# A change to a kernel

A Trainium2 kernel in Tile for eight cores. Each change is traced through the code before it is run; then its result is given, and at the end why.

## The inputs

From the reference program:

~~~python
D_MODEL = 2048
BATCH = 1
SEQ = 256
DEPTH = 2
BLOCK_Q = 128
RMS_EPS = 1e-6
ROPE_THETA = 10000.0
MASK_VALUE = -1e30
DA_HEADS = 8
DA_QK_DIM = 128
DA_V_DIM = 2 * DA_QK_DIM
DA_WIDTH = DA_HEADS * DA_V_DIM
LAMBDA_STD = 0.1
SB_HEADS = 16
SB_HEAD_DIM = 128
SB_WIDTH = SB_HEADS * SB_HEAD_DIM
SEGMENT_SIZES = (
    2 * DA_HEADS * DA_QK_DIM,
    2 * DA_HEADS * DA_QK_DIM,
    DA_WIDTH,
    DA_WIDTH,
    SB_WIDTH,
    SB_WIDTH,
    SB_WIDTH,
    SB_WIDTH,
    D_MODEL,
    D_MODEL,
)
IN_COLS = sum(SEGMENT_SIZES)
kernel_name = "hybrid_diffattn_stickbreaking_gated"
_drawn_inputs = setup_float32
def setup_float32(seed: int = 0) -> dict:
    key = jax.random.key(0)
    ks = jax.random.split(key, 13)
    f32 = jnp.float32
    x = jax.random.normal(ks[0], (BATCH, SEQ, D_MODEL), f32)
    norm_gain = 1.0 + 0.02 * jax.random.normal(ks[1], (DEPTH, D_MODEL), f32)
    w_in = jax.random.normal(ks[2], (DEPTH, D_MODEL, IN_COLS), f32) * D_MODEL ** -0.5
    qk_q_gain = 1.0 + 0.02 * jax.random.normal(ks[3], (DEPTH, DA_QK_DIM), f32)
    qk_k_gain = 1.0 + 0.02 * jax.random.normal(ks[4], (DEPTH, DA_QK_DIM), f32)
    lambda_q1 = LAMBDA_STD * jax.random.normal(ks[5], (DEPTH, DA_QK_DIM), f32)
    lambda_k1 = LAMBDA_STD * jax.random.normal(ks[6], (DEPTH, DA_QK_DIM), f32)
    lambda_q2 = LAMBDA_STD * jax.random.normal(ks[7], (DEPTH, DA_QK_DIM), f32)
    lambda_k2 = LAMBDA_STD * jax.random.normal(ks[8], (DEPTH, DA_QK_DIM), f32)
    subln_gain = 1.0 + 0.02 * jax.random.normal(ks[9], (DEPTH, DA_V_DIM), f32)
    w_branch_a = jax.random.normal(ks[10], (DEPTH, DA_WIDTH, D_MODEL), f32) * DA_WIDTH ** -0.5
    w_branch_b = jax.random.normal(ks[11], (DEPTH, SB_WIDTH, D_MODEL), f32) * SB_WIDTH ** -0.5
    w_out = jax.random.normal(ks[12], (DEPTH, D_MODEL, D_MODEL), f32) * D_MODEL ** -0.5
    return {"x": x, "norm_gain": norm_gain, "w_in": w_in,
            "qk_q_gain": qk_q_gain, "qk_k_gain": qk_k_gain,
            "lambda_q1": lambda_q1, "lambda_k1": lambda_k1,
            "lambda_q2": lambda_q2, "lambda_k2": lambda_k2,
            "subln_gain": subln_gain, "w_branch_a": w_branch_a,
            "w_branch_b": w_branch_b, "w_out": w_out}
def setup_float32(seed=0):
    import zlib
    import numpy as np
    out = dict(_drawn_inputs(seed))
    spreads = {}
    factors = {'norm_gain': 3.514,
     'qk_q_gain': 8.0,
     'qk_k_gain': 8.0,
     'lambda_k2': 7.793,
     'subln_gain': 8.0}
    for name, (base, spread) in spreads.items():
        noise = np.random.default_rng([zlib.crc32(name.encode()), seed]).standard_normal(out[name].shape)
        drawn = base * np.exp(spread * noise) if base else spread * noise
        out[name] = __import__('jax').numpy.asarray(drawn.astype(out[name].dtype))
    for name, factor in factors.items():
        out[name] = (out[name] * factor).astype(out[name].dtype)
    return out
def setup_inputs():
    return {k: jnp.asarray(v).astype(jnp.bfloat16) for k, v in setup_float32(0).items()}
~~~

## The kernel

This version passes the check below. Parts that the changes do not touch are left out, as marked.

~~~python
import math
import ml_dtypes
import numpy as np
import concourse.bass as bass
from concourse import mybir
F32 = mybir.dt.float32
F32R = mybir.dt.float32r
F16 = mybir.dt.float16
BF = mybir.dt.bfloat16
I32 = mybir.dt.int32
AF = mybir.ActivationFunctionType
OP = mybir.AluOpType
# ... lines 13 to 21 left out
NEG = -1e30
# ... lines 23 to 26 left out
        "w_branch_a": (None, None, c),
        "w_branch_b": (None, None, c),
        "w_out": (None, None, c),
    }
def _tables():
# ... lines 32 to 40 stand in the diff
    causal = np.where(i[None, :] <= i[:, None], 0.0, NEG).astype(np.float32)
# ... lines 42 to 50 stand in the diff
    f32c, bfc = _consts()
    const_np = nc.inline_tensor(f32c, name="const_mats")
    const_bf = nc.inline_tensor(bfc, name="const_bf")
    nc.scalar.preload_act_table_set("natural_log_exp_and_others")
    from contextlib import ExitStack
    with ExitStack() as st:
        one = st.enter_context(tc.tile_pool(name="one", bufs=1))
        wp = st.enter_context(tc.tile_pool(name="wp", bufs=16))
        tp2 = st.enter_context(tc.tile_pool(name="tp2", bufs=6))
        w32p = st.enter_context(tc.tile_pool(name="w32p", bufs=4))
        wk = st.enter_context(tc.tile_pool(name="wk", bufs=1))
        wk2 = st.enter_context(tc.tile_pool(name="wk2", bufs=2))
        sm = st.enter_context(tc.tile_pool(name="sm", bufs=4))
        ps = st.enter_context(tc.tile_pool(name="ps", bufs=1, space=bass.MemoryType.PSUM))
        def ptile(tag, shape=(128, 512), dt=F32, bufs=2):
            return ps.tile(list(shape), dt, tag=tag, name=tag, bufs=bufs)
        hg16 = [one.tile([128, 8, 256], F16, name=f"hg16_{b}") for b in range(2)]
        hg32 = [one.tile([128, 8, 257], F32R, name=f"hg32_{b}") for b in range(2)]
        gua = [one.tile([128, 8, 256], F16, name=f"gua{b}") for b in range(2)]
        gub = [one.tile([128, 8, 256], F16, name=f"gub{b}") for b in range(2)]
        gy = [one.tile([128, 8, 256], F16, name=f"gy{b}") for b in range(2)]
        gx = [t[:].bitcast(BF) for t in gua]
        G = [list(range(8))]
        NS = 4 * 3 + 4 + 2 + 2
        shared = [t[:] for grp in (hg16, hg32, gua, gub, gy) for t in grp]
        cc = st.enter_context(tc.collective(replica_groups=G, shared_outs=shared, sems=NS))
        st.enter_context(tc.manual_schedule(engines={PE, SP, POOL}))
        sems = list(cc.sems)
        def bcast(dst, src):
            s = sems.pop(0)
# ... lines 81 to 106 stand in the diff
            )
            nc.sync.dma_start(grow2[2:6, :], ins["subln_gain"].rearrange("l (j p) -> (l j) p", p=128))
            for i, name in enumerate(("lambda_q1", "lambda_q2", "lambda_k1", "lambda_k2")):
                nc.sync.dma_start(grow2[6 + 2 * i : 8 + 2 * i, :], ins[name][:, :])
            nc.sync.dma_start(
                xo_in[:], ins["x"][0][:, bass.ds(pid * 256, 256)].rearrange("(b p) n -> p b n", p=128)
            )
        def seg_load(l, a, b2, nm, gate):
            tiles = []
            for i in range(4):
                t = wp.tile([128, 4, 512], BF, tag="w", name=f"w{nm}{l}_{i}")
# ... lines 118 to 129 left out
        W = [{}, {}]
        def load(l, nm, gate=False):
            if nm in SEG:
                W[l][nm] = seg_load(l, *SEG[nm], nm, gate)
                return
            W[l][nm] = []
            if nm == "ab":
                for i in range(4):
                    t = wp.tile([128, 2, 4, 256], BF, tag="w", name=f"wab{l}_{i}")
                    for j, n2 in enumerate(("w_branch_b", "w_branch_a")):
                        nc.sync.dma_start(
                            t[:, j], ins[n2][l][i * 512 : (i + 1) * 512, :].rearrange("(k p) n -> p k n", p=128)
                        )
                    W[l][nm].append(t)
            else:
                for i in range(2):
                    t = wp.tile([128, 8, 256], BF, tag="w", name=f"wo{l}_{i}")
                    for j in range(2):
                        nc.sync.dma_start(
                            t[:, j * 4 : (j + 1) * 4],
                            ins["w_out"][l][i * 1024 + j * 512 : i * 1024 + (j + 1) * 512, :].rearrange(
                                "(k p) n -> p k n", p=128
                            ),
                        )
                    W[l][nm].append(t)
        def convert0():
            W[0]["qk32"] = []
            for i in range(4):
                t = w32p.tile([128, 4, 512], F32R, tag="w32", name=f"w32_0_{i}")
                w = W[0]["qk"][i]
# ... lines 160 to 183 stand in the diff
        gown = g2T[:, 0:2]
        growf = one.tile([32, 128], F32, name="growf")
        grow2f = one.tile([14, 128], F32, name="grow2f")
        epst = one.tile([128, 1], F32, name="epst")
        nc.vector.memset(epst[:], EPS)
        xoT = [one.tile([128, 256], F32, name=f"xoT{b}") for b in range(2)]
        NR = {}
        rstd, rp, eprp, ss, diag = {}, {}, {}, {}, {}
        def prep(b):
            ss[b] = sm.tile([128, 2], F32, tag="ss0", name="ss0")
            junk = tp2.tile([128, 256], BF, tag="t2k", name="junk")
            nc.scalar.activation(junk[:, 0:256], xt[b][:, 0:256], AF.Square, accum_out=ss[b][:, 0:1])
            v = sm.tile([128, 1], F32, tag="v0", name="v0")
            nc.vector.tensor_scalar(v[:], ss[b][:, 0:1], 1.0 / 256, EPS, OP.mult, OP.add)
            nc.scalar.activation(v[:], v[:], AF.Ln)
            rs = sm.tile([128, 1], F32, tag="rs0", name="rs0")
            nc.scalar.activation(rs[:], v[:], AF.Exp, scale=-0.5)
            r = one.tile([128, 1], F32, name=f"rp{b}")
# ... lines 202 to 212 stand in the diff
            for i in idx:
                tp = ptile("tr")
                for k in range(4):
                    kk = i * 4 + k
                    nc.tensor.matmul(
# ... lines 218 to 231 stand in the diff
            nc.scalar.activation(junkl[:, 0:1792], xt[b][:, 256:2048], AF.Square, accum_out=ss[b][:, 1:2])
            e = one.tile([128, 1], F32, name=f"eprp{b}")
            nc.vector.tensor_scalar(e[:], r[:], r[:], EPS, OP.mult, OP.mult)
            eprp[b] = e
            sv = sm.tile([128, 1], F32, tag="sv", name="sv")
            nc.vector.tensor_tensor(sv[:], ss[b][:, 0:1], ss[b][:, 1:2], OP.add)
            nc.vector.tensor_scalar(sv[:], sv[:], r[:], r[:], OP.mult, OP.mult)
            nc.vector.tensor_scalar(sv[:], sv[:], 1.0 / 2048, e[:], OP.mult, OP.add)
            nc.scalar.activation(sv[:], sv[:], AF.Ln)
            rd = one.tile([128, 1], F32, name=f"rstd0_{b}")
            nc.scalar.activation(rd[:], sv[:], AF.Exp, scale=-0.5)
            rstd[0, b] = rd
        def rows(l, b):
# ... lines 245 to 267 stand in the diff
                li = 0.8 - 0.6 * math.exp(-0.3 * l)
                nlam[l] = one.tile([128, 1], F32, name=f"nlam{l}")
                nc.vector.tensor_tensor(nlam[l][:], le[:, 2 + l : 3 + l], le[:, l : l + 1], OP.subtract)
                nc.vector.tensor_scalar(nlam[l][:], nlam[l][:], li, None, OP.subtract)
                nsg[l] = one.tile([128, 2], F32, name=f"nsg{l}")
                nc.vector.tensor_scalar(nsg[l][:], g2T[:, 2 + 2 * l : 4 + 2 * l], li - 1.0, None, OP.mult)
        def own_x():
            for b in range(2):
                tp = ptile("tr")
                for j in range(2):
                    nc.tensor.matmul(
                        tp[:, j * 128 : (j + 1) * 128], xo_in[:, b, j * 128 : (j + 1) * 128], idb, start=True, stop=True
                    )
                nc.vector.tensor_copy(xoT[b][:], tp[:, 0:256])
        CT, ST, nsg, nlam = {}, {}, {}, {}
        def tables(l):
# ... lines 284 to 305 stand in the diff
                        start=(k == 0 and g == 0), stop=(k == 15 and g == 3), skip_group_check=True,
                    )
            return p
        KT, SKT, V = {}, {}, {}
        for l in range(2):
            KT[l] = wk.tile([128, 2, 256], F32, tag="KT", name="KT")
            SKT[l] = wk.tile([128, 2, 256], F16, tag="SKT", name="SKT")
            V[l] = wk.tile([128, 2, 512], F16, tag="V", name="V")
        class Blk:
# ... lines 315 to 321 stand in the diff
                for i in range(4):
                    for t in blks:
# ... lines 324 to 329 stand in the diff
            def R(s):
                l, b = s.l, s.b
                sred = sm.tile([128, 1], F32, tag="sred", name="sred")
                nc.vector.tensor_reduce(
                    sred[:], hg32[b][:, :, 256:257].bitcast(F32).rearrange("p r o -> p (r o)"), AX.X, OP.add
                )
                nc.vector.tensor_scalar(sred[:], sred[:], -1.0 / 2048, eprp[b][:], OP.mult, OP.add)
                nc.scalar.activation(sred[:], sred[:], AF.Ln)
                rd = one.tile([128, 1], F32, name=f"rstd1_{b}")
                nc.scalar.activation(rd[:], sred[:], AF.Exp, scale=-0.5)
                rstd[l, b] = rd
                rows(l, b)
            def QP(s):
# ... lines 343 to 357 left out
                qn = tp2.tile([128, 4, 128], F32, tag="t2k", name="qn")
# ... lines 359 to 362 left out
                ta = tp2.tile([128, 4, 128], F32, tag="t2k", name="ta")
                tb = tp2.tile([128, 4, 128], F32, tag="t2k", name="tb")
                def v4(t):
                    return t[:].rearrange("p (i m) d -> p i m d", i=2)
                ct, sn = CT[l, b], ST[l, b]
                nc.vector.tensor_tensor(
                    v4(ta), v4(qn), ct[:].unsqueeze(2).to_broadcast([128, 2, 2, 128]), OP.mult
                )
                for lo, ro in ((0, 64), (64, 0)):
                    nc.vector.tensor_tensor(
                        v4(tb)[:, :, :, lo : lo + 64], v4(qn)[:, :, :, ro : ro + 64],
                        sn[:, :, lo : lo + 64].unsqueeze(2).to_broadcast([128, 2, 2, 64]), OP.mult,
                    )
                nc.vector.tensor_tensor(ta[:], ta[:], tb[:], OP.add)
                s.qr = ta
# ... lines 378 to 384 stand in the diff
            def DS(s):
                l, b, N, kT = s.l, s.b, s.nk * 128, KT[s.l]
                sc = ptile("sc")
                scv = sc[:, 0 : 2 * N].rearrange("p (m k) -> p m k", m=2)
                for m in range(2):
                    nc.tensor.matmul(scv[:, m, :], s.qT[:, m, :], kT[:, m, 0:N], start=(m == 0), stop=False,
                                     skip_group_check=True)
                    nc.tensor.matmul(scv[:, m, b * 128 : N], idb, mcaus, start=False, stop=(m == 1),
                                     skip_group_check=True)
                mx = sm.tile([128, 2], F32, tag="mx", name="mx")
                nc.vector.tensor_reduce(mx[:], scv, AX.X, OP.max, negate=True)
                pr = tp2.tile([128, 2, 256], F32, tag="t2k", name="pr")
# ... lines 397 to 401 left out
                rc = sm.tile([128, 2], F32, tag="rc", name="rc")
                nc.vector.reciprocal(rc[:], s2[:])
                nc.vector.tensor_scalar(pr[:, 1, 0:N], pr[:, 1, 0:N], rc[:, 1:2], nlam[l][:], OP.mult, OP.mult)
                s.a16 = wk2.tile([128, 256], F16, tag="a16", name="a16")
                nc.vector.scalar_tensor_tensor(
                    s.a16[:, 0:N], pr[:, 0, 0:N], rc[:, 0:1], pr[:, 1, 0:N], OP.mult, OP.add
                )
            def AT(s):
                N = s.nk * 128
                tp = ptile("tr", (128, 512), F16)
                for kt in range(s.nk):
# ... lines 413 to 420 stand in the diff
                s.sqT = wk2.tile([128, 2, 128], F16, tag="sqT", name="sqT")
                nc.vector.scalar_tensor_tensor(
                    s.sqT[:], p[:, 0:256].rearrange("p (m t) -> p m t", m=2), -SCALE, nr, OP.mult, OP.mult
                )
                nc.vector.scalar_tensor_tensor(
                    SKT[s.l][:, :, s.tok], p[:, 256:512].rearrange("p (m t) -> p m t", m=2), -1.0, nr, OP.mult, OP.mult
                )
            def SS(s):
                b, nk, N, skT = s.b, s.nk, s.nk * 128, SKT[s.l]
                s.sc = sc = ptile("sc")
                scv = sc[:, 0 : 2 * N].rearrange("p (h k q) -> p h k q", h=2, k=nk)
                for h in range(2):
                    for kt in range(nk):
                        diag = kt == b
                        nc.tensor.matmul(
                            scv[:, h, kt], skT[:, h, kt * 128 : (kt + 1) * 128], s.sqT[:, h, :],
                            start=(h == 0 and kt == 0), stop=False, skip_group_check=True,
                        )
                        if diag:
                            nc.tensor.matmul(scv[:, h, kt], idb, mstrict, start=False, stop=(h == 1),
                                             skip_group_check=True)
                zc = tp2.tile([128, 512], F32, tag="t2k", name="zc")
# ... lines 443 to 466 stand in the diff
            def OUT(s):
                nk, vv = s.nk, V[s.l]
                wv = s.wT[:, 0 : 2 * nk * 128].rearrange("p (h k q) -> p h k q", h=2, k=nk)
                s.ov = ov = ptile("ov", bufs=1)
                for h in range(2):
                    for kt in range(nk):
                        nc.tensor.matmul(
                            ov[:, 256 + h * 128 : 384 + h * 128], vv[:, kt, 256 + h * 128 : 384 + h * 128],
                            wv[:, h, kt], start=(kt == 0), stop=(kt == nk - 1),
                        )
                for j in range(2):
                    for kt in range(nk):
                        nc.tensor.matmul(
                            ov[:, j * 128 : (j + 1) * 128], vv[:, kt, j * 128 : (j + 1) * 128],
                            s.aT[:, kt * 128 : (kt + 1) * 128], start=(kt == 0), stop=(kt == nk - 1),
                        )
                s.oj = wk.tile([128, 256], F32R, tag="oj", name="oj")
                nc.scalar.activation(s.oj[:], ov[:, 0:256], AF.Square)
            def RO(s):
                tp = ptile("tr")
                for j in range(2):
                    nc.tensor.matmul(tp[:, 0:128], mean256[:], s.oj[:, j * 128 : (j + 1) * 128], start=(j == 0),
                                     stop=(j == 1))
                ro = wk.tile([128, 128], F32, tag="ro", name="ro")
                nc.scalar.activation(ro[:], tp[:, 0:128], AF.Ln, bias=epst[:])
                nc.scalar.activation(ro[:], ro[:], AF.Exp, scale=-0.5)
                s.on = wk.tile([128, 2, 128], F32, tag="on", name="on")
                nc.vector.tensor_tensor(
                    s.on[:], s.ov[:, 0:256].rearrange("p (j t) -> p j t", j=2),
                    ro[:].unsqueeze(1).to_broadcast([128, 2, 128]), OP.mult,
                )
            def sig(s, p, out):
                z = tp2.tile([128, 512], F32, tag="t2k", name="z")
                nc.vector.tensor_tensor(
                    z[:].rearrange("p (g t) -> p g t", g=4), p[:].rearrange("p (g t) -> p g t", g=4),
                    NR[s.l, s.b][:, 0:1, :].to_broadcast([128, 4, 128]), OP.mult,
                )
                nc.vector.tensor_scalar(out[:], z[:], 40.0, None, OP.min)
                nc.scalar.activation(out[:], out[:], AF.Exp)
# ... lines 506 to 513 stand in the diff
                nc.vector.scalar_tensor_tensor(
                    s.sz[:, 256:512], z[:, 256:512], -1.0, nz[:, 256:512], OP.mult, OP.mult
                )
                for j in range(2):
                    nc.vector.scalar_tensor_tensor(
                        s.sz[:, j * 128 : (j + 1) * 128], z[:, j * 128 : (j + 1) * 128], nsg[s.l][:, j : j + 1],
# ... lines 520 to 534 stand in the diff
                b, wt = s.b, W[s.l]["ab"]
                p = ptile("pj", bufs=3)
                for i, src in enumerate((gub, gua)):
                    if i == 1 and mid:
                        mid()
                    for k in range(16):
                        for j in range(2):
                            nc.tensor.matmul(
                                p[:, i * 256 + j * 128 : i * 256 + (j + 1) * 128],
                                wt[k // 4][:, i, k % 4, j * 128 : (j + 1) * 128], chunk(src[b], k),
                                start=(i == 0 and k == 0 and j == 0), stop=(i == 1 and k == 15 and j == 1),
                                skip_group_check=True,
                            )
                yt = tp2.tile([128, 512], F32, tag="t2k", name="yt")
# ... lines 549 to 552 left out
            def Bh(s, j):
                b, wt = s.b, W[s.l]["ab"]
                p = ptile("pj", bufs=3)
# ... lines 556 to 561 left out
                yt = tp2.tile([128, 2, 128], F32, tag="t2k", name="yt")
# ... lines 563 to 569 left out
            def O(s):
                b, wt = s.b, W[s.l]["o"]
                p = ptile("pj", bufs=3)
                for k in range(16):
                    for j in range(2):
                        nc.tensor.matmul(
                            p[:, j * 128 : (j + 1) * 128], wt[k // 8][:, k % 8, j * 128 : (j + 1) * 128],
                            chunk(gy[b], k), start=(k == 0 and j == 0), stop=(k == 15 and j == 1),
                            skip_group_check=True,
                        )
                nc.vector.tensor_tensor(xoT[b][:], p[:, 0:256], xoT[b][:], OP.add)
                xs = wk.tile([128, 2, 128], F32, tag="xs", name="xs")
                nc.vector.scalar_tensor_tensor(
                    xs[:], xoT[b][:].rearrange("p (j t) -> p j t", j=2), -1.0,
                    NR[0, b][:, 1:2, :].to_broadcast([128, 2, 128]), OP.mult, OP.mult,
                )
                pay = wk.tile([128, 256], F16, tag="payx", name="payx")
# ... lines 587 to 598 stand in the diff
                    nc.tensor.matmul(tp[:, 0:1], s.xq[:, j], nones[:, 0:1], start=(j == 0), stop=(j == 1))
                nc.vector.tensor_copy(s.pay32[:, 256:257].bitcast(F32), tp[:, 0:1])
                bcast(hg32[s.b][:], s.pay32[:])
            def F(s, halves):
                b, wt = s.b, W[s.l]["o"]
                n = 256 // halves
                ps_ = [ptile("pj", bufs=3) for _ in range(halves)]
# ... lines 606 to 612 stand in the diff
                for hf, p in enumerate(ps_):
                    for k in order:
                        nc.tensor.matmul(
                            p[:, 0:n], chunk(gy[b], k), wt[k // 8][:, k % 8, hf * n : (hf + 1) * n],
                            start=False, stop=(k == 15), skip_group_check=True,
                        )
                    xf = wk2.tile([128, 256], BF, tag="xf", name="xf")
                    nc.vector.tensor_copy(xf[:, 0:n], p[:, 0:n])
                    bcast(gx[b][:, :, hf * n : (hf + 1) * n], xf[:, 0:n])
                nc.sync.dma_start(
                    outs[0][0, b * 128 : (b + 1) * 128, :].rearrange("p (r f) -> p r f", r=8), gx[b]
                )
# ... lines 625 to 709 stand in the diff
        c0.F(1)
        c1.F(2)
~~~

## The check

Each version is built for the chip and then run in the instruction-level simulator with its race detector on. The run must end, and the outputs must be finite and agree with the reference within bounds. A version can fail by a data race, a semaphore race, a deadlock, NaN or inf, wrong values, a read of memory that it has not written, or a refusal by the build. The simulator fills memory that was never written with NaN and refuses most reads of bytes that still belong to an earlier tile. Tile gives a tile its slot at its first write; tiles of one tag take their slots in the order in which the code first writes them, while other ready work may be reordered; a deadlock over slots is found when the kernel is built.

## Change 1, to the kernel above

~~~diff
--- before.py
+++ after.py
@@ -32,9 +32,8 @@
     d = 128
     inv = np.exp(-(np.arange(0, d, 2, dtype=np.float32) / d) * np.float32(math.log(10000.0))).astype(np.float32)
     ang = np.arange(256, dtype=np.float32)[:, None] * inv[None, :]
-    cos, sin = np.cos(ang).astype(np.float32), np.sin(ang).astype(np.float32)
-    t = np.stack([np.concatenate([cos, cos], 1), np.concatenate([-sin, sin], 1)], 1)
-    return np.ascontiguousarray(t.reshape(2, 128, 2, 128).transpose(1, 0, 2, 3)).astype(np.float32)
+    t = np.stack([np.cos(ang), np.sin(ang)], 1).astype(np.float32)
+    return np.ascontiguousarray(t.reshape(2, 128, 2, 64).transpose(1, 0, 2, 3)).astype(np.float32)
 def _consts():
     i = np.arange(128)
     ident = np.eye(128, dtype=np.float32)
@@ -42,9 +41,8 @@
     strict_t = np.where(i[:, None] < i[None, :], 0.0, NEG).astype(np.float32)
     tri = np.where(i[:, None] >= i[None, :], -1.0, 0.0).astype(np.float32)
     ones = -np.ones((128, 128), np.float32)
-    f32 = np.ascontiguousarray(np.stack([ident, tri, ones], 1))
-    bf = np.ascontiguousarray(np.stack([ident, causal, strict_t], 1)).astype(ml_dtypes.bfloat16)
-    return f32, bf
+    bf = np.ascontiguousarray(np.stack([ident, causal, strict_t, tri, ones], 1)).astype(ml_dtypes.bfloat16)
+    return ident, bf
 def kernel(tc, ins, outs):
     nc = tc.nc
     cos_sin = nc.inline_tensor(_tables(), name="rope_tables")
@@ -81,26 +79,29 @@
             inc = cc.remote_dma_broadcast_einops(dst, src, remote_sem=s, repeat="R p f -> S p R f")
             cc.wait_inc(s, inc, acquire=[dst])
         xt = [wp.tile([128, 2048], BF, tag="w", name=f"xt{b}") for b in range(2)]
-        cm = one.tile([128, 3, 128], F32, name="cm")
-        bmat = one.tile([128, 3, 128], BF, name="bmat")
+        ident = one.tile([128, 128], F32, name="ident")
+        bmat = one.tile([128, 5, 128], BF, name="bmat")
+        nones = one.tile([128, 128], F32, name="nones")
+        warm = wk.tile([128, 512], BF, tag="sz", name="warm")
+        nc.vector.memset(warm[:], 0.0)
+        nc.vector.memset(nones[:], -1.0)
         grow = one.tile([32, 128], BF, name="grow")
         grow2 = one.tile([14, 128], BF, name="grow2")
-        cs = one.tile([128, 2, 2, 128], F32, name="cs")
+        cs = one.tile([128, 2, 2, 64], F32, name="cs")
         xo_in = one.tile([128, 2, 256], BF, name="xo_in")
         gains = one.tile([128, 2, 256], BF, name="gains")
         nc.scalar.dma_start(grow[:], ins["norm_gain"].rearrange("l (k p) -> (l k) p", p=128))
-        nc.scalar.dma_start(cm[:, 0, :], const_np[:, 0, :])
-        for b in range(2):
-            for lo, hi in ((0, 256), (256, 1024), (1024, 2048)):
-                nc.sync.dma_start(xt[b][:, lo:hi], ins["x"][0, b * 128 : (b + 1) * 128, lo:hi])
+        nc.scalar.dma_start(ident[:], const_np[:, :])
+        for b, lo, hi in ((0, 0, 256), (0, 256, 1024), (1, 0, 256), (0, 1024, 2048), (1, 256, 2048)):
+            nc.sync.dma_start(xt[b][:, lo:hi], ins["x"][0, b * 128 : (b + 1) * 128, lo:hi])
         pid = nc.sync.partition_id()
-        def load_late():
+        def load_gains():
             for i, name in enumerate(("qk_q_gain", "qk_k_gain")):
                 nc.sync.dma_start(
                     gains[:, i, :], ins[name].rearrange("l c -> (l c)").unsqueeze(0).to_broadcast([128, 256])
                 )
             nc.sync.dma_start(cs[:], cos_sin[:, :, :, :])
-            nc.sync.dma_start(cm[:, 1:3, :], const_np[:, 1:3, :])
+        def load_late():
             nc.sync.dma_start(bmat[:], const_bf[:, :, :])
             nc.sync.dma_start(
                 grow2[0:2, :], ins["norm_gain"][1, bass.ds(pid * 256, 256)].rearrange("(j p) -> j p", p=128)
@@ -160,24 +161,25 @@
                 nc.vector.tensor_copy(t[:, 0, :], w[:, 0, :])
                 nc.gpsimd.tensor_copy(t[:, 3, :], w[:, 3, :])
                 for k in (1, 2):
-                    nc.scalar.copy(t[:, k, :], w[:, k, :])
+                    a = nc.scalar.copy(t[:, k, :], w[:, k, :])
+                with tc.issue_after(a.ins):
+                    prep16(0, i)
                 W[0]["qk32"].append(t)
-        def convert1(*idx):
-            gate = sm.tile([128, 1], F32, tag="gate", name="gate")
-            nc.gpsimd.memset(gate[:], 1.0)
-            for i in idx:
+            return a
+        def convert1(after_act, after_dve):
+            W[1]["qk32"] = []
+            for i in range(4):
                 t = w32p.tile([128, 4, 512], F32R, tag="w32", name=f"w32_1_{i}")
                 w = W[1]["qk"][i]
-                for k in range(4):
-                    if k % 2:
-                        nc.scalar.activation(t[:, k, :], w[:, k, :], AF.Copy, scale=gate[:])
-                    else:
-                        nc.vector.tensor_scalar(t[:, k, :], w[:, k, :], gate[:], None, OP.mult)
-                W[1].setdefault("qk32", []).append(t)
-        ident = cm[:, 0, :]
+                with tc.issue_after(after_act.ins), tc.issue_after(after_dve.ins):
+                    for k in range(4):
+                        if k % 2:
+                            nc.scalar.copy(t[:, k, :], w[:, k, :])
+                        else:
+                            nc.vector.tensor_copy(t[:, k, :], w[:, k, :])
+                W[1]["qk32"].append(t)
         id16 = one.tile([128, 128], F16, name="id16")
-        idb, mcaus, mstrict = bmat[:, 0, :], bmat[:, 1, :], bmat[:, 2, :]
-        tri, nones = cm[:, 1, :], cm[:, 2, :]
+        idb, mcaus, mstrict, tri, nonesb = (bmat[:, i, :] for i in range(5))
         mean256 = one.tile([128, 128], F32R, name="mean256")
         gT = one.tile([128, 16], F32, name="gT")
         g2T = one.tile([128, 14], F32, name="g2T")
@@ -202,11 +204,11 @@
             nc.vector.tensor_scalar(r[:].bitcast(I32), rs[:].bitcast(I32), 0x7F800000, None, OP.bitwise_and)
             rp[b] = r
             dg = wk2.tile([128, 128], BF, tag="diag", name="diag")
-            nc.vector.tensor_scalar(dg[:], ident, r[:], None, OP.mult)
+            nc.vector.tensor_scalar(dg[:], ident[:], r[:], None, OP.mult)
             if b == 0:
                 nc.vector.tensor_copy(growf[:], grow[:])
                 gps = ptile("ov", bufs=1)
-                nc.tensor.transpose(gps[:, 0:32], growf[:], cm[0:32, 0, 0:32])
+                nc.tensor.transpose(gps[:, 0:32], growf[:], ident[0:32, 0:32])
                 nc.vector.tensor_copy(gT[:], gps[:, 0:16])
             diag[b] = dg
         def flip(b, *idx):
@@ -218,14 +220,22 @@
                         tp[:, k * 128 : (k + 1) * 128], xt[b][:, kk * 128 : (kk + 1) * 128], diag[b][:],
                         start=True, stop=True,
                     )
+                if b == 0 and i % 2:
+                    for k in range(4):
+                        kk = i * 4 + k
+                        nc.scalar.activation(
+                            hg32[b][:, kk // 2, (kk % 2) * 128 : (kk % 2) * 128 + 128],
+                            tp[:, k * 128 : (k + 1) * 128], AF.Copy, scale=gT[:, kk : kk + 1],
+                        )
+                    continue
                 nc.vector.tensor_tensor(
                     hg32[b][:, 2 * i : 2 * i + 2, 0:256].rearrange("p r (j t) -> p r j t", j=2),
                     tp[:].rearrange("p (r j t) -> p r j t", r=2, j=2),
                     gT[:, i * 4 : i * 4 + 4].rearrange("p (r j) -> p r j", r=2).unsqueeze(3)
                     .to_broadcast([128, 2, 2, 128]), OP.mult,
                 )
-        def prep16(b):
-            for i in range(4):
+        def prep16(b, *idx):
+            for i in idx:
                 nc.scalar.copy(hg16[b][:, 2 * i : 2 * i + 2, :], hg32[b][:, 2 * i : 2 * i + 2, 0:256].bitcast(F32))
         def exact(b):
             r = rp[b]
@@ -245,23 +255,23 @@
             n = 2 if l == 0 else 1
             dg = wk2.tile([128, 2, 128], F32, tag="dgr", name="dgr")
             for i, c in enumerate((rstd[l, b], rp[b])[:n]):
-                nc.vector.tensor_scalar(dg[:, i], ident, c[:], None, OP.mult)
+                nc.vector.tensor_scalar(dg[:, i], ident[:], c[:], None, OP.mult)
             tp = ptile("tr")
-            nc.tensor.matmul(tp[:, 0 : n * 128], nones, dg[:, 0:n], start=True, stop=True)
+            nc.tensor.matmul(tp[:, 0 : n * 128], nones[:], dg[:, 0:n], start=True, stop=True)
             NR[l, b] = one.tile([128, n, 128], F32, name=f"NR{l}{b}")
             nc.vector.tensor_copy(NR[l, b][:], tp[:, 0 : n * 128].rearrange("p (n t) -> p n t", n=n))
         def late_consts():
-            nc.vector.tensor_copy(id16[:], ident)
-            nc.vector.tensor_scalar(mean256[:], nones, -1.0 / 256, None, OP.mult)
+            nc.vector.tensor_copy(id16[:], ident[:])
+            nc.vector.tensor_scalar(mean256[:], nones[:], -1.0 / 256, None, OP.mult)
             nc.vector.tensor_copy(grow2f[:], grow2[:])
             gps = ptile("ov", bufs=1)
-            nc.tensor.transpose(gps[:, 0:14], grow2f[:], cm[0:14, 0, 0:14])
+            nc.tensor.transpose(gps[:, 0:14], grow2f[:], ident[0:14, 0:14])
             nc.vector.tensor_copy(g2T[:], gps[:, 0:14])
             lp = sm.tile([128, 4], F32, tag="lp", name="lp", bufs=1)
             nc.vector.tensor_tensor(lp[:], g2T[:, 6:10], g2T[:, 10:14], OP.mult)
             return gps, lp
         def late_consts2(gps, lp):
-            nc.tensor.matmul(gps[:, 16:20], nones, lp[:], start=True, stop=True)
+            nc.tensor.matmul(gps[:, 16:20], nones[:], lp[:], start=True, stop=True)
             le = sm.tile([128, 4], F32, tag="le", name="le", bufs=1)
             nc.scalar.activation(le[:], gps[:, 16:20], AF.Exp, scale=-1.0)
             for l in range(2):
@@ -284,22 +294,29 @@
             gf = sm.tile([128, 2, 128], F32, tag="gf", name="gf", bufs=1)
             nc.gpsimd.tensor_scalar(gf[:, 0], gains[:, 0, l * 128 : (l + 1) * 128], SCALE, None, OP.mult)
             nc.gpsimd.tensor_copy(gf[:, 1], gains[:, 1, l * 128 : (l + 1) * 128])
+            gfn = sm.tile([128, 2, 64], F32, tag="gfn", name="gfn", bufs=1)
+            nc.gpsimd.tensor_scalar(gfn[:], gf[:, :, 64:128], -1.0, None, OP.mult)
             for b in range(2):
                 CT[l, b] = one.tile([128, 2, 128], F32, name=f"CT{l}{b}")
                 ST[l, b] = one.tile([128, 2, 128], F32, name=f"ST{l}{b}")
                 for i in range(2):
-                    nc.gpsimd.tensor_tensor(CT[l, b][:, i, :], cs[:, b, 0, :], gf[:, i], OP.mult)
-                    nc.gpsimd.tensor_tensor(ST[l, b][:, i, 0:64], cs[:, b, 1, 0:64], gf[:, i, 64:128], OP.mult)
-                    nc.gpsimd.tensor_tensor(ST[l, b][:, i, 64:128], cs[:, b, 1, 64:128], gf[:, i, 0:64], OP.mult)
+                    nc.gpsimd.tensor_tensor(
+                        CT[l, b][:, i, :].rearrange("p (h d) -> p h d", h=2), gf[:, i].rearrange("p (h d) -> p h d", h=2),
+                        cs[:, b, 0:1, :].to_broadcast([128, 2, 64]), OP.mult,
+                    )
+                    nc.gpsimd.tensor_tensor(ST[l, b][:, i, 0:64], cs[:, b, 1, :], gfn[:, i], OP.mult)
+                    nc.gpsimd.tensor_tensor(ST[l, b][:, i, 64:128], cs[:, b, 1, :], gf[:, i, 0:64], OP.mult)
         def h16(b, k):
             return hg16[b][:, k // 2, (k % 2) * 128 : (k % 2) * 128 + 128]
         def h32(b, k):
             return hg32[b][:, k // 2, (k % 2) * 128 : (k % 2) * 128 + 128]
         def chunk(t, k):
             return t[:, k // 2, (k % 2) * 128 : (k % 2) * 128 + 128]
-        def projT(b, wt):
+        def projT(b, wt, mid=None):
             p = ptile("pj", bufs=3)
             for k in range(16):
+                if mid and k in mid:
+                    mid[k]()
                 for g in range(4):
                     nc.tensor.matmul(
                         p[:, g * 128 : (g + 1) * 128], wt[k // 4][:, k % 4, g * 128 : (g + 1) * 128], h16(b, k),
@@ -315,7 +332,7 @@
             def __init__(s, l, b):
                 s.l, s.b, s.nk = l, b, b + 1
                 s.tok = slice(b * 128, (b + 1) * 128)
-            def Q(s, *others, pre=None):
+            def Q(s, *others, pre=None, mid=None):
                 blks = (s,) + others
                 for t in blks:
                     t.qp = ptile("pj", bufs=3)
@@ -324,6 +341,8 @@
                         if pre:
                             pre(i, t.b)
                         for k in range(4 * i, 4 * i + 4):
+                            if mid and k in mid:
+                                mid[k]()
                             nc.tensor.matmul(
                                 t.qp[:], h32(t.b, k), W[s.l]["qk32"][i][:, k % 4, :], start=(k == 0), stop=(k == 15)
                             )
@@ -378,7 +397,7 @@
             def QT(s):
                 tp = ptile("tr")
                 for g in range(4):
-                    nc.tensor.transpose(tp[:, g * 128 : (g + 1) * 128], s.qr[:, g], ident)
+                    nc.tensor.transpose(tp[:, g * 128 : (g + 1) * 128], s.qr[:, g], ident[:])
                 s.qT = wk2.tile([128, 2, 128], F32, tag="qT", name="qT")
                 nc.vector.tensor_copy(s.qT[:], tp[:, 0:256].rearrange("p (m t) -> p m t", m=2))
                 nc.scalar.copy(KT[s.l][:, :, s.tok], tp[:, 256:512].rearrange("p (m t) -> p m t", m=2))
@@ -413,8 +432,21 @@
                     nc.tensor.transpose(tp[:, kt * 128 : (kt + 1) * 128], s.a16[:, kt * 128 : (kt + 1) * 128], id16[:])
                 s.aT = wk2.tile([128, 256], F16, tag="aT", name="aT")
                 nc.vector.tensor_copy(s.aT[:, 0:N], tp[:, 0:N])
-            def K(s):
-                s.kp = projT(s.b, W[s.l]["sqk"])
+            def K(s, mid=None):
+                s.kp = projT(s.b, W[s.l]["sqk"], mid)
+            def K2(s, o, mid):
+                s.kp, o.kp = ptile("pj", bufs=3), ptile("sc")
+                for i in range(4):
+                    if i in mid:
+                        mid[i]()
+                    for t in (s, o):
+                        for k in range(4 * i, 4 * i + 4):
+                            for g in range(4):
+                                nc.tensor.matmul(
+                                    t.kp[:, g * 128 : (g + 1) * 128], W[s.l]["sqk"][i][:, k % 4, g * 128 : (g + 1) * 128],
+                                    h16(t.b, k), start=(k == 0 and g == 0), stop=(k == 15 and g == 3),
+                                    skip_group_check=True,
+                                )
             def KP(s):
                 p = s.kp
                 nr = NR[s.l, s.b][:, 0:1, :].to_broadcast([128, 2, 128])
@@ -443,24 +475,31 @@
                 nc.vector.tensor_scalar(zc[:, 0 : 2 * N], sc[:, 0 : 2 * N], 40.0, None, OP.min)
                 nc.scalar.activation(zc[:, 0 : 2 * N], zc[:, 0 : 2 * N], AF.Exp)
                 nc.scalar.activation(zc[:, 0 : 2 * N], zc[:, 0 : 2 * N], AF.Ln, bias=1.0)
-                s.spt = tp2.tile([128, 512], F32, tag="t2k", name="spt")
-                nc.vector.tensor_tensor(s.spt[:, 0 : 2 * N], zc[:, 0 : 2 * N], sc[:, 0 : 2 * N], OP.max)
+                nc.vector.tensor_tensor(zc[:, 0 : 2 * N], zc[:, 0 : 2 * N], sc[:, 0 : 2 * N], OP.max)
+                s.spt = tp2.tile([128, 2, 512], BF, tag="t2k", name="spt")
+                nc.scalar.copy(s.spt[:, 0, 0 : 2 * N], zc[:, 0 : 2 * N])
+                nc.vector.tensor_tensor(
+                    s.spt[:, 1, 0 : 2 * N], zc[:, 0 : 2 * N], s.spt[:, 0, 0 : 2 * N], OP.subtract
+                )
             def SC(s):
                 nk, N, sc = s.nk, s.nk * 128, s.sc
                 scv = sc[:, 0 : 2 * N].rearrange("p (h k q) -> p h k q", h=2, k=nk)
-                spv = s.spt[:, 0 : 2 * N].rearrange("p (h k q) -> p h k q", h=2, k=nk)
-                for h in range(2):
-                    for kt in range(nk):
-                        nc.tensor.matmul(scv[:, h, kt], tri, spv[:, h, kt], start=False, stop=False,
-                                         skip_group_check=True)
-                        if kt == 0 and nk == 2:
-                            nc.tensor.matmul(scv[:, h, 0], nones, spv[:, h, 1], start=False, stop=False,
+                for part in range(2):
+                    spv = s.spt[:, part, 0 : 2 * N].rearrange("p (h k q) -> p h k q", h=2, k=nk)
+                    for h in range(2):
+                        for kt in range(nk):
+                            nc.tensor.matmul(scv[:, h, kt], tri, spv[:, h, kt], start=False, stop=False,
                                              skip_group_check=True)
+                            if kt == 0 and nk == 2:
+                                nc.tensor.matmul(scv[:, h, 0], nonesb, spv[:, h, 1], start=False, stop=False,
+                                                 skip_group_check=True)
                 s.wT = wk.tile([128, 512], F16, tag="wT", name="wT")
                 nc.scalar.activation(s.wT[:, 0 : 2 * N], sc[:, 0 : 2 * N], AF.Exp)
-            def Vp(s):
+            def Vp(s, mid=None):
                 p = ptile("pj", bufs=3)
                 for k in range(16):
+                    if mid and k in mid:
+                        mid[k]()
                     nc.tensor.matmul(p[:], h16(s.b, k), W[s.l]["v"][k // 4][:, k % 4, :], start=(k == 0),
                                      stop=(k == 15))
                 nc.scalar.activation(V[s.l][:, s.b, :], p[:], AF.Copy, scale=rstd[s.l, s.b][:])
@@ -506,8 +545,8 @@
                 nc.scalar.activation(out[:], out[:], AF.Ln, bias=1.0)
                 nc.scalar.activation(out[:], out[:], AF.Exp, scale=-1.0)
                 return z
-            def Z(s):
-                p = projT(s.b, W[s.l]["z"])
+            def Z(s, mid=None):
+                p = projT(s.b, W[s.l]["z"], mid)
                 nz = tp2.tile([128, 512], F32, tag="t2k", name="nz")
                 z = s.sig(p, nz)
                 s.sz = wk.tile([128, 512], F32, tag="sz", name="sz")
@@ -520,15 +559,20 @@
                         nz[:, j * 128 : (j + 1) * 128], OP.mult, OP.mult,
                     )
             def U(s):
+                s.Ub()
+                s.Ua()
+            def Ub(s):
                 b = s.b
                 pay = wk.tile([128, 256], F16, tag="payb", name="payb")
                 nc.vector.tensor_tensor(pay[:], s.ov[:, 256:512], s.sz[:, 256:512], OP.mult)
                 bcast(gub[b][:], pay[:])
+            def Ua(s):
+                b = s.b
                 pay = wk.tile([128, 256], F16, tag="paya", name="paya")
                 nc.vector.tensor_tensor(pay[:], s.on[:].rearrange("p j t -> p (j t)"), s.sz[:, 0:256], OP.mult)
                 bcast(gua[b][:], pay[:])
-            def Gt(s):
-                p = projT(s.b, W[s.l]["g"])
+            def Gt(s, mid=None):
+                p = projT(s.b, W[s.l]["g"], mid)
                 s.gg = wk.tile([128, 512], F32, tag="gg", name="gg")
                 s.sig(p, s.gg)
             def B(s, mid=None):
@@ -587,12 +631,12 @@
                 s.pay32 = wk.tile([128, 257], F32R, tag="payx32", name="payx32")
                 for j in range(2):
                     nc.scalar.activation(pay[:, j * 128 : (j + 1) * 128], xs[:, j], AF.Copy, scale=gown[:, j : j + 1])
-                    nc.vector.tensor_scalar(
+                    s.last_dve = nc.vector.tensor_scalar(
                         s.pay32[:, j * 128 : (j + 1) * 128], xs[:, j], gown[:, j : j + 1], None, OP.mult
                     )
                 bcast(hg16[b][:], pay[:])
                 s.xq = wk.tile([128, 2, 128], F32, tag="xq", name="xq")
-                nc.scalar.activation(s.xq[:], xs[:], AF.Square)
+                s.last_act = nc.scalar.activation(s.xq[:], xs[:], AF.Square)
             def OS(s):
                 tp = ptile("tr")
                 for j in range(2):
@@ -606,7 +650,7 @@
                 for j in range(2):
                     hf = j * halves // 2
                     nc.tensor.matmul(
-                        ps_[hf][:, j * 128 - hf * n : (j + 1) * 128 - hf * n], xoT[b][:, j * 128 : (j + 1) * 128], ident,
+                        ps_[hf][:, j * 128 - hf * n : (j + 1) * 128 - hf * n], xoT[b][:, j * 128 : (j + 1) * 128], ident[:],
                         start=(j == 0 or halves == 2), stop=False, skip_group_check=True,
                     )
                 order = list(range(0, 16, 2)) + list(range(1, 16, 2))
@@ -625,85 +669,81 @@
         a0, a1, c0, c1 = Blk(0, 0), Blk(0, 1), Blk(1, 0), Blk(1, 1)
         load(0, "qk")
         junkl = wp.tile([128, 2048], BF, tag="w", name="junkl")
-        load_late()
+        load_gains()
+        wps = ptile("ov", bufs=1)
+        for _ in range(9):
+            nc.tensor.matmul(wps[:], warm[:, 0:128], warm[:], start=True, stop=True)
         prep(0)
         flip(0, 0, 1, 2, 3)
         prep(1)
-        convert0()
-        exact(0)
-        exact(1)
+        last = convert0()
+        with tc.issue_after(last.ins):
+            exact(0)
+            exact(1)
         def pre(i, b):
             if (i, b) == (0, 0):
                 flip(1, 0, 1)
             if (i, b) == (0, 1):
                 flip(1, 2, 3)
-        for nm in ("sqk", "v", "z", "g", "ab", "o"):
+        load(0, "sqk")
+        load_late()
+        for nm in ("v", "z", "g", "ab", "o"):
             load(0, nm)
         tables(0)
         a0.Q(a1, pre=pre)
-        prep16(0)
-        prep16(1)
+        with tc.issue_after(last.ins):
+            prep16(1, 0, 1, 2, 3)
         a0.QP()
-        a0.K()
-        rows(0, 0)
-        rows(0, 1)
+        lc = []
+        a0.K2(a1, {3: lambda: (rows(0, 0), rows(0, 1))})
         a0.KP()
+        a1.KP()
         a1.QP()
-        a1.K()
-        a1.KP()
         tables(1)
-        lc = late_consts()
-        a0.SS()
-        a0.QT()
+        a0.Vp({2: a0.SS, 8: lambda: (a0.QT(), lc.extend(late_consts())), 14: a1.QT})
         late_consts2(*lc)
-        a0.Vp()
-        a1.QT(); a0.DS(); a0.SC(); a1.SS()
-        a1.Vp()
-        a1.DS(); a0.AT(); a0.OUT(); a1.SC()
-        a0.Z()
-        a0.RO(); a0.U(); a1.AT()
+        a0.DS()
+        a1.Vp({3: a0.SC, 7: a1.SS, 10: a1.DS, 14: a0.AT})
         own_x()
+        a0.OUT()
+        a1.SC()
+        a0.Z({3: a0.RO, 8: a1.AT})
+        a0.U()
         a1.Z()
         a1.OUT()
-        a0.Gt()
-        a1.RO(); a1.U()
+        a0.Gt({5: a1.RO})
+        a1.U()
         for nm in ("sqk", "qk", "v"):
             load(1, nm)
-        convert1(0, 1)
         a0.B()
         a1.Gt()
         a0.O()
+        convert1(a0.last_act, a0.last_dve)
         a1.B(a0.OS)
         load(1, "z", True)
-        convert1(2, 3)
         c0.K()
         c0.R()
         a1.O()
         c0.KP()
         c0.SS()
-        c0.Q()
-        a1.OS()
-        for nm in ("g", "ab", "o"):
-            load(1, nm, nm == "g")
+        c0.Q(mid={8: lambda: (a1.OS(), [load(1, nm, nm == "g") for nm in ("g", "ab", "o")]), 12: c0.SC})
         c0.QP()
         c0.Vp()
-        c0.SC()
-        c0.QT()
-        c1.K()
-        c1.R(); c1.KP()
-        c0.DS(); c1.SS()
-        c1.Vp()
-        c0.AT(); c0.OUT(); c1.SC()
-        c1.Q()
-        c0.RO(); c1.QP()
-        c0.Z()
+        c1.K({8: c0.QT})
+        c1.R()
+        c1.KP()
+        c0.DS()
+        c1.Q(mid={6: c1.SS, 13: c0.AT})
+        c1.QP()
+        c1.Vp({4: c0.OUT, 10: c0.RO, 12: c1.SC})
+        c0.Z({7: c1.QT})
         c0.U()
-        c0.Gt()
-        c1.QT(); c1.DS()
-        c1.Z()
-        c1.AT(); c1.OUT()
+        c1.DS()
+        c0.Gt({11: c1.AT})
+        c1.OUT()
+        c1.Z({4: c1.RO})
+        c1.U()
         c0.B()
-        c1.RO(); c1.U()
         c1.Gt()
         c1.Bh(0)
         c1.Bh(1)
~~~

### Trace

1. Hunks in order.
- `_tables`: cos and sin stored once, 64 wide. `_consts`: f32 identity only; `tri` and `ones` go to bf16.
- Setup: `ident`, `bmat` with 5 planes, `nones` by memset, `warm` in tag `sz`, `cs` 64 wide; x split into five DMAs; `load_gains` split from `load_late`.
- `convert0` interleaves `prep16(0, i)`; `convert1` uses `issue_after` instead of a gate.
- `flip` gives odd i of block 0 to ScalarE.
- `tables` adds `gfn`. `projT`, `Q`, `Vp`, `Z`, `Gt` and `K` take `mid`; new `K2` puts one projection in tag `sc`.
- `SS`/`SC`: `spt` becomes a bf16 pair. `U` is split. `O` keeps `last_act` and `last_dve`. The main order is rewritten.

2. Tables. `t` is (256,2,64); reshaped and transposed it is [p, b, cos/sin, 64], matching `cs`. The old sine row was [-sin, sin]. Now `ST[..0:64]` is `cs[:, b, 1, :]` times `gfn`, which is -gf[64:128], and `ST[..64:128]` is sin times gf[0:64]. Same products. CT multiplies both halves by one cos row. The Pool operands are all SBUF. `gains` and `cs` come from `load_gains()`, called before `tables(0)`.

3. Constants. `const_np[:, :]` is [128,128], as is `ident`. The bf16 stack order is identity, causal, strict, tri, ones, matching the unpacking; the generator yields five slices. -1 and 0 are exact in bf16. `nones` is set before `rows`, `mean256` and `OS` read it. Each `cm` use in the printed lines is replaced. Space per partition: -1536+512+512 for `cm`, +512 for `bmat`, -1024 for `cs`, +512 for `gfn`: net -512 bytes.

4. x loads: block 0 covers 0-256, 256-1024, 1024-2048; block 1 covers 0-256 and 256-2048. Complete.

5. Warm-up. `warm` is memset over its full 512 columns before nine matmuls of 512 fp32 columns, one bank. Does its `ov` bank (bufs=1) block `gps` of `prep(0)`? The nine matmuls are the only accessors and come first in PE order, so the bank frees. The `sz` slot is next needed by `a0.Z`, far later.

6. `flip`. For i=1, kk runs 4..7, rows 2 and 3, halves kk%2, scale `gT[:, kk:kk+1]`; i=3 gives rows 6 and 7. These are the bytes the vector form wrote. `gT` is written in `prep(0)`. ScalarE may read PSUM and take a [128,1] scale.

7. `convert0`. `prep16(0, i)` reads hg32[0] rows 2i, 2i+1, already written by `flip(0, 0, 1, 2, 3)`. The NoSync edge puts it behind `a`, an earlier ScalarE instruction, so no cycle. `exact` behind `last` likewise: `last` waits for the qk loads alone, which precede. `prep16(1,...)` is traced after `a0.Q`, whose `pre` does both `flip(1,..)` calls, and before `K2` reads h16(1).

8. `K2` and PSUM. Tag pj: qp0, qp1, kp0 fill three banks; `a0.Vp` takes qp0's, released by `a0.QP`. Tag sc (2): a1.kp, a0.SS, a0.DS (needs a1.kp released: `a1.KP()` precedes), then a1.SS at k=7 of `a1.Vp` and a1.DS at k=10 (between them they need both banks: a0.SS's, released by `SC` at k=3, and a0.DS's, whose readers wait on nothing later). `start` falls only on k=0, g=0, as in `projT`. Each `mid` call writes tags tr, sc or ov, so an open pj group never shares a bank with it and its `first_mm` cannot clear it; the Trainium skill's PSUM page limits the clearing to one bank.

9. Layer 1 sc: c0.SS; c0.DS; c1.SS at k=6 of `c1.Q`, after `c0.SC` at k=12 of `c0.Q`; c1.DS after. Tag ov: c0.OUT at k=4 of `c1.Vp`, c0.RO at 10, `c0.U` before `c1.OUT`. No tile waits on a later user.

10. bufs=1 working tiles. `wT`: a0.SC, a0.OUT, then a1.SC; c0.SC, c0.OUT at 4, c1.SC at 12. `sz`: a0.Z, a0.U, a1.Z, a1.U, c0.Z, c0.U, c1.Z, c1.U. `on`: a0.RO, a0.U, a1.RO in `a0.Gt`. KT[1] is first written by `c0.QT`, after `a1.DS`; SKT[1] after `a1.SS`; V[1] after `a1.OUT`. Clear.

11. Tag t2k, six slots. Held longest: both `qr` until the `QT` calls at k=8 and k=14 of `a0.Vp`, and spt0 until k=3 of `a1.Vp`: three, leaving three for transients such as zc and pr. The lines opening `QP` are left out, so its other transients are not counted; the printed qn and tb fit. In layer 1 spt0 is released before `c0.QP`, and c1's spt overlaps one `qr`.

12. `SS`/`SC` values. zc = max(softplus, sc); hi is bf16(zc), lo is bf16(zc - hi), about 16 bits together. Masked entries give softplus 0, max 0. Both halves pass through tri and -1 in fp32 PSUM, with operands both bf16. Does the lost precision matter? With terms of some tens the remainder is near 1e-4 to 1e-3 in the exponent, and large sums give weights near zero. The stored `wT` is F16 anyway.

13. Late constants. `lc` is filled at k=8 of `a0.Vp`; `late_consts2(*lc)` follows, before `a0.DS` reads `nlam` and `Z` reads `nsg`. `id16` precedes a0.AT, `mean256` precedes RO, `bmat` is loaded before v. `own_x` runs before `a0.O` needs xoT.

14. `convert1`. The w32 slots of layer 0 are free after `a0.Q`. qk1 tiles are the 34th to 37th in tag w, needing tiles 18 to 21 (z, g) released: `a1.Gt` precedes. The edges point back to instructions of `a0.O`, so nothing older waits on a newer one. The removed gate carried a start-time order; data waits on the loads remain.

15. Layer 1 loads in `c0.Q` at k=8: g fits in qk1's freed slots, ab needs sqk1 released by `c1.K`, o needs v1 released by `c1.Vp`. Does a blocked SP hold either? Their inputs, hg16[1] and hg32[1], are sent by `a1.O` and by `a1.OS()`, traced before the loads. The gate inside `seg_load` is left out.

16. Remote writes. hg16[0] is overwritten by other cores' `O`, which needs this core's gy; a1.kp, Vp, Z and Gt are earlier in PE order than that payload's producer. hg32[1] is sent after `a1.O`, long after `a1.Q` and `prep16(1)`. gx over gua waits for gy from every core. The printed sends and the pop order stay identical on all cores, and `Ub` then `Ua` keeps the count.

17. Weighing: no fault was found. The riskiest new access is a1.kp in tag `sc`, closed by `a1.KP()` ahead of `a0.SS` and `a0.DS`; next is the bf16 split, closed by the second term `spt[:, 1]`. Residual doubt lies in t2k slots and unseen lines. The forecast is a pass.

Verdict before the run: it passes the check (chance of passing: 83 in 100).

### Result

The version passed the check.

## Why change 1 passed

A near version deadlocked:

~~~text
concourse.bass_interp.DeadlockException: Deadlock detected!
Tile sc_753 (needed by I-754, InstMatmult from kernel.py::409) is waiting for a slot of tag 'sc' (without tag= or offset=, a tile's tag is its name) of pool 'ps' (bufs=2); all of that tag's slots are held by sc_673, sc_738.
Tile wo0_0_372 (needed by I-373, InstDMACopy from kernel.py::149) is waiting for a slot of tag 'w' of pool 'wp' (bufs=16); all of that tag's slots are held by wab0_0_360, wab0_1_363, wab0_2_366, wab0_3_369, wg0_0_348, wg0_1_351, wg0_2_354, wg0_3_357, wv0_0_324, wv0_1_327, wv0_2_330, wv0_3_333, wz0_0_336, wz0_1_339, wz0_2_342, wz0_3_345.
[cut]
~~~

From that version to this one:

~~~diff
--- before.py
+++ after.py
@@ -681,5 +681,4 @@
             exact(0)
             exact(1)
-            prep16(1, 0, 1, 2, 3)
         def pre(i, b):
             if (i, b) == (0, 0):
@@ -693,4 +692,6 @@
         tables(0)
         a0.Q(a1, pre=pre)
+        with tc.issue_after(last.ins):
+            prep16(1, 0, 1, 2, 3)
         a0.QP()
         lc = []
@@ -702,7 +703,6 @@
         a0.Vp({2: a0.SS, 8: lambda: (a0.QT(), lc.extend(late_consts())), 14: a1.QT})
         late_consts2(*lc)
-        a1.SS()
         a0.DS()
-        a1.Vp({6: lambda: (a0.SC(), a1.DS()), 13: a0.AT})
+        a1.Vp({3: a0.SC, 7: a1.SS, 10: a1.DS, 14: a0.AT})
         own_x()
         a0.OUT()
~~~

The easiest place to break was the two-bank PSUM tag `sc`. In code order it carries five layer-0 tiles: `a1.kp` from `K2`, then the tiles of `a0.SS`, `a0.DS`, `a1.SS` and `a1.DS`. A slot comes back only after its tile's last accessor, and `manual_schedule` keeps PE in code order. The tile of `a0.SS` therefore stays held until `SC` has accumulated into it and its Exp has read it.

The passing order runs `a0.DS()` first, in the bank `a1.KP()` released. Then `a1.Vp({3: a0.SC, 7: a1.SS, 10: a1.DS, 14: a0.AT})` puts `a0.SC` ahead of `a1.SS`, so at no point do two `SS` tiles hold both banks in front of a `DS`.

The near version called `a1.SS()` before `a0.DS()` and left `a0.SC` at k=6 of `a1.Vp`. Both banks then held `SS` tiles, `sc_673` and `sc_738`. The `a0.DS` matmul, I-754 (line 409 is the first matmul of `DS`), waited for a bank that only `a0.SC` or `a1.SC`, both behind it on PE, could free.

The waiting `wo0_0_372` follows likely from this: `a1.Vp` also stood behind that matmul, so the `wv0` tiles stayed held. The slot rule comes from the message and Tile's release rule. Tile found this while building, so no program existed.

The diff also moves `prep16(1, 0, 1, 2, 3)`. The near version traced it before the `flip(1, ..)` calls in `pre` wrote hg32[1], so it read memory not yet written. That is a second fault, which the message does not report; step 7 of the trace checks that order in the passing version.

On a chip. No chip run of this version is shown, and a pass in the simulator leaves that open.

The trace in hindsight. Step 8 decided it: it lists the `sc` tiles in order and sees that `SC` at k=3 frees a bank before `a1.SS` at k=7.

Step 16 is false in one name: "a1.kp, Vp, Z and Gt" are given as readers of hg16[0], but `K2` reads `h16(t.b, k)`, so `a1.kp` reads hg16[1]; the block 0 reader is `a0.kp`, also in `K2` and also earlier on PE.

Step 3's "net -512 bytes" leaves out the `gate` tile removed from `convert1` (four slots in `sm`), so the drop is somewhat larger unless the left-out lines of `seg_load` still use that tag.

Step 11 rested on the left-out lines of `QP`, and step 15 on the left-out gate in `seg_load`; the pass settles both for this build. It also settles, for the test inputs, step 12's bf16 split.

To carry over. When a reorder interleaves blocks over a PSUM tag with few slots, list that tag's tiles in first-write order and check that for each new tile a slot is freed by accessors, on whatever engine, that wait on nothing behind that tile's first write on the engine kept in code order.
